# A change to a kernel

A Trainium2 kernel in Tile for eight cores. Each change is traced through the code before it is run; then its result is given, and at the end why.

## The inputs

From the reference program:

~~~python
D_MODEL = 1024
BATCH = 1
SEQ = 2048
DEPTH = 1
DEC_BATCH = 1
DEC_SEQ = 256
PAST_LEN = 128
MIX_WIDTH = D_MODEL
FNET_WIDTH = D_MODEL // 2
FNET_GROUPS = 4
FNET_GROUP_DIM = FNET_WIDTH // FNET_GROUPS
RET_WIDTH = MIX_WIDTH - FNET_WIDTH
RET_HEADS = 4
RET_HEAD_DIM = RET_WIDTH // RET_HEADS
D_FF = 4 * D_MODEL
CHUNK = 128
ROPE_BASE = 10000.0
EPS = 1e-6
N_MOD = 6
IN_WIDTH = FNET_WIDTH + 4 * RET_WIDTH
SPLITS = (FNET_WIDTH, FNET_WIDTH + RET_WIDTH, FNET_WIDTH + 2 * RET_WIDTH, FNET_WIDTH + 3 * RET_WIDTH)
DECAY_OFFSET_FWD = 0.0
DECAY_OFFSET_BWD = 0.5
kernel_name = "hymba_fnet_retnet_adaln_encoder"
_drawn_inputs = setup_float32
def setup_float32(seed: int = 0) -> dict:
    key = jax.random.key(0)
    ks = jax.random.split(key, 16)
    f32 = jnp.float32
    nrm = lambda k, shape, s: jax.random.normal(k, shape, f32) * s
    return {
        "x_prompt": nrm(ks[0], (BATCH, SEQ, D_MODEL), 1.0),
        "x_sample": nrm(ks[1], (DEC_BATCH, DEC_SEQ, D_MODEL), 1.0),
        "c_prompt": nrm(ks[2], (BATCH, D_MODEL), 1.0),
        "c_sample": nrm(ks[3], (DEC_BATCH, D_MODEL), 1.0),
        "ada_w": nrm(ks[4], (DEPTH, D_MODEL, N_MOD * D_MODEL), 0.5 * D_MODEL ** -0.5),
        "ada_b": nrm(ks[5], (DEPTH, N_MOD * D_MODEL), 0.02),
        "norm_mix": 1.0 + nrm(ks[6], (DEPTH, D_MODEL), 0.02),
        "w_in": nrm(ks[7], (DEPTH, D_MODEL, IN_WIDTH), D_MODEL ** -0.5),
        "w_fnet": nrm(ks[8], (DEPTH, FNET_GROUPS, FNET_GROUP_DIM, FNET_GROUP_DIM), FNET_GROUP_DIM ** -0.5),
        "w_out": nrm(ks[9], (DEPTH, MIX_WIDTH, D_MODEL), MIX_WIDTH ** -0.5),
        "norm_mlp": 1.0 + nrm(ks[10], (DEPTH, D_MODEL), 0.02),
        "w_mlp_in": nrm(ks[11], (DEPTH, D_MODEL, D_FF), D_MODEL ** -0.5),
        "w_mlp_out": nrm(ks[12], (DEPTH, D_FF, D_MODEL), D_FF ** -0.5),
        "norm_final": 1.0 + nrm(ks[13], (D_MODEL,), 0.02),
    }
def setup_float32(seed=0):
    import zlib
    import numpy as np
    out = dict(_drawn_inputs(seed))
    spreads = {}
    factors = {'norm_mix': 8.0, 'norm_mlp': 6.355, 'norm_final': 2.75}
    for name, (base, spread) in spreads.items():
        noise = np.random.default_rng([zlib.crc32(name.encode()), seed]).standard_normal(out[name].shape)
        drawn = base * np.exp(spread * noise) if base else spread * noise
        out[name] = __import__('jax').numpy.asarray(drawn.astype(out[name].dtype))
    for name, factor in factors.items():
        out[name] = (out[name] * factor).astype(out[name].dtype)
    return out
def setup_inputs():
    return {k: jnp.asarray(v).astype(jnp.bfloat16) for k, v in setup_float32(0).items()}
~~~

## The kernel

This version passes the check below. Parts that the changes do not touch are left out, as marked.

~~~python
import math
import numpy as np
import ml_dtypes
import concourse.bass as bass
import concourse.tile as tile
from concourse import mybir
from concourse.libnrt import PhysicalAddress, get_dma_mask_from_physical, logical_to_physical_core_id
BF = mybir.dt.bfloat16
F32 = mybir.dt.float32
ACT = mybir.ActivationFunctionType
ALU = mybir.AluOpType
AX = mybir.AxisListType
SP_, SS_ = 2048, 256
D = 1024
EPS = 1e-6
GROUPS = [list(range(8))]
_AX8 = ("core_a", "core_b", "hbm")
def input_shard_spec():
    return {
        "x_sample": (None, _AX8, None),
    }
def _bf(a):
    return np.ascontiguousarray(np.asarray(a, np.float32)).astype(ml_dtypes.bfloat16)
def _tables():
    T = {}
# ... lines 26 to 47 left out
    def rot(pos):
        ang = pos[..., None] * inv
        c, s = np.cos(ang), np.sin(ang)
        return np.stack([np.concatenate([c, c], -1), np.concatenate([-s, s], -1)], -2)
# ... lines 52 to 81 left out
def kernel(tc, ins, outs):
    nc = tc.nc
    T = {k: nc.inline_tensor(v, name="tab_" + k) for k, v in _tables().items()}
    V, S, G, PE = nc.vector, nc.scalar, nc.gpsimd, nc.tensor
    MULT, ADD, SUB = ALU.mult, ALU.add, ALU.subtract
    DEP = mybir.DependencyInfo(mybir.DependencyClass.Sync, mybir.DependencyReason.DATA)
    SCHED = mybir.DependencyInfo(mybir.DependencyClass.NoSync, mybir.DependencyReason.SCHED_ONLY)
    triggers = []
    def exchange(pairs, stream, after=None, **pat):
        outs_ = [o for o, _ in pairs]
        with tc.collective(replica_groups=GROUPS, shared_outs=outs_, sems=1, stream=stream) as cc:
            (recv,) = cc.sems
            inc = 0
            for o, i in pairs:
                inc += cc.remote_dma_broadcast_einops(o, i, remote_sem=recv, **pat)
                if after is not None:
                    tc.add_manual_dep(cc.last_trigger.ins, after.ins.name, DEP)
                if triggers:
                    tc.add_manual_dep(cc.last_trigger.ins, triggers[-1].ins.name, SCHED)
                triggers.append(cc.last_trigger)
            cc.wait_inc(recv, inc, acquire=outs_)
    def route(arm, rank):
        mine = arm.logical % 8
        node = arm.node_id_4
        me = logical_to_physical_core_id(arm.logical, node)
        peer = logical_to_physical_core_id(arm.logical - mine + rank, node)
        pa = PhysicalAddress.from_phys(peer, node_id=node)
        return pa.pnc, pa.rid, get_dma_mask_from_physical(me, peer)
    def to_rank0(pairs, bufs):
        count = len(pairs(1))
        with tc.collective(replica_groups=GROUPS, shared_outs=bufs, sems=count, stream="out") as cc:
            for arm in tc.SwitchCoreId([mybir.EngineType.Pool], n=128):
                mine = arm.logical % 8
                if mine == 0:
                    cc.wait_entry_barrier(synchronizes=bufs)
                    inc = 0
                    for r in range(1, 8):
                        me = logical_to_physical_core_id(arm.logical, arm.node_id_4)
                        peer = logical_to_physical_core_id(arm.logical + r, arm.node_id_4)
                        inc += get_dma_mask_from_physical(peer, me).bit_count()
                    for recv, (o, _, whole) in zip(cc.sems, pairs(1)):
                        cc.wait_inc(recv, inc, acquire=[whole])
                else:
                    pnc, rid, mask = route(arm, 0)
                    for recv, (o, i, _) in zip(cc.sems, pairs(mine)):
                        cc.remote_dma(o, i, remote_sem=recv, pid=pnc, routing_id=rid, dma_engine_mask=mask)
    bulk = []
    def load(out, in_, after=None, lag=2):
        d = nc.sync.dma_start(out=out, in_=in_)
        if after is not None:
            tc.add_manual_dep(d.ins, after.ins.name, DEP)
        if len(bulk) >= lag:
            tc.add_manual_dep(d.ins, bulk[-lag].ins.name, DEP)
        bulk.append(d)
        return d
    ORD = {mybir.EngineType.PE, mybir.EngineType.DVE, mybir.EngineType.Activation, mybir.EngineType.SP}
    with (tc.sbuf_pool(name="A", bufs=1) as A, tc.psum_pool(name="ps", bufs=1) as PSP,
          tc.manual_schedule(engines=ORD)):
        def mm(shape=(128, 512), dt=F32):
            return PSP.tile(list(shape), dt, name="mm", tag="mm", bufs=5)
        def trp(shape):
            return PSP.tile(list(shape), BF, name="tr", tag="tr", bufs=2)
        def small(shape):
            return PSP.tile(list(shape), F32, name="sm", tag="sm", bufs=1)
        def sb(name, shape, dt=BF, tag=None, bufs=1):
            return A.tile(list(shape), dt, name=name, tag=tag or name, bufs=bufs)
        def ring(name, shape=(128, 8, 512)):
            return A.tile(list(shape), BF, name=name, tag="w", bufs=11)
        def sl(name):
            return T[name][bass.ds(pid, 1)].squeeze(0)
        adaw = ins["ada_w"][0].rearrange("(k p) n -> p k n", p=128)
        winv = ins["w_in"][0].rearrange("(k p) n -> p k n", p=128)
# ... lines 154 to 158 left out
        S.preload_act_table_set("silu_and_others")
        win = [None] * 5
        win[0] = ring("win0")
        S.dma_start(out=win[0][:, 0:8:4, :], in_=winv[:, 0:8:4, 0:512])
        S.dma_start(out=craw[0:8, :], in_=ins["c_prompt"][0].rearrange("(k p) -> k p", p=128))
        S.dma_start(out=craw[8:16, :], in_=ins["c_sample"][0].rearrange("(k p) -> k p", p=128))
        graw = sb("graw", (56, 128))
        graw2 = sb("graw2", (16, 128))
        pid = nc.sync.partition_id()
        G.memset(identb[:], 0.0)
        G.affine_select(out=identb[:], in_=identb[:], compare_op=ALU.not_equal, fill=1.0, base=0,
                        pattern=[[-1, 128]], channel_multiplier=1)
        nc.sync.dma_start(out=adaA[:], in_=adaw[:, :, bass.ds(pid * 256, 256)])
        nc.sync.dma_start(out=xp[:, 0, :], in_=ins["x_prompt"][0][bass.ds(pid * 128, 128), :])
        nc.sync.dma_start(out=xp[:, 1, :], in_=ins["x_prompt"][0][bass.ds(pid * -128 + 1920, 128), :])
        nc.sync.dma_start(out=graw[8:56, :], in_=ins["ada_b"][0].rearrange("(k p) -> k p", p=128))
        nc.sync.dma_start(out=graw[0:8, :], in_=ins["norm_mix"][0].rearrange("(k p) -> k p", p=128))
        nc.sync.dma_start(out=xsm[:], in_=ins["x_sample"][0])
        load(win[0][:, 1:8:4, :], winv[:, 1:8:4, 0:512])
        eps = sb("eps", (128, 1), F32)
        V.memset(eps[:], EPS)
        onesb = sb("onesb", (128, 512))
        V.memset(onesb[:], 1.0)
        cT = sb("cT", (128, 8, 2, 32))
        V.memset(cT[:], 0.0)
        ssq = sb("ssq", (128, 5), F32)
        V.memset(ssq[:], 1.0)
        def warm(n, tag="mm", bufs=5):
            pw = PSP.tile([128, 512], F32, name="pw", tag=tag, bufs=bufs)
            for _ in range(n):
                PE.matmul(pw[:], lhsT=onesb[:, 0:128], rhs=onesb[:], start=True, stop=True)
        warm(8)
        csil = sb("csil", (16, 128))
        junk = sb("junk", (128, 1024), tag="rsq", bufs=2)
# ... lines 193 to 196 left out
        V.tensor_copy(cT[:, :, :, 0], pc[:].rearrange("p (c k) -> p k c", c=2))
        def mods_mm(wt, n, nm):
            pm = small([128, n])
            for k in range(8):
                for q in range(4):
                    PE.matmul(pm[q * 32:(q + 1) * 32, :], lhsT=cT[:, k, q // 2, :],
                              rhs=wt[:, k, (q % 2) * n:(q % 2 + 1) * n],
                              start=(k == 0), stop=(k == 7), skip_group_check=True)
            mo = sb("mo" + nm, (128, n))
            last = (S.copy if nm == "B" else V.tensor_copy)(mo[:], pm[:])
            mg = sb("mg" + nm, (4, 8, n), tag="st" if nm == "A" else "adaA")
            exchange([(mg[:], mo[0:128:32, :])], "m" + nm, repeat="R q f -> S q R f")
            return mg, last
        def mods_t(mg, n, bT, nm, pool=None):
            z = n // 128
            pt = pool((128, 8, z, 4), BF) if pool else trp([128, 8, z, 4])
            for r in range(8):
                for i in range(z):
                    PE.transpose(pt[:, r, i, :], mg[:, r, i * 128:(i + 1) * 128], identb[0:4, 0:4])
            mt = sb("mt" + nm, (128, 16 * z, 2), F32)
            for c in range(2):
                V.tensor_tensor(mt[:, :, c].rearrange("p (r h i) -> p r h i", r=8, h=2),
                                pt[:, :, :, 2 * c:2 * c + 2].rearrange("p r i h -> p r h i"),
                                bT.rearrange("p (r h i) -> p r h i", r=8, h=2), ADD)
            return mt
        xT = sb("xT", (128, 8, 288))
        hT = sb("hT", (128, 8, 288))
        dg = sb("dg", (128, 2, 128), tag="rt1", bufs=2)
        xns = sb("xns", (32, 1024), tag="xns")
        rawT = []
        def raw_t(t):
            pt = mm((128, 8, 128), BF)
            for k in range(8):
                PE.transpose(pt[:, k, :], xp[:, t, k * 128:(k + 1) * 128], identb[:])
            rawT.append(pt)
        junk2 = sb("junk2", (128, 1024), tag="rsq", bufs=2)
        lnv = sb("lnv", (128, 3), F32)
        rstd = sb("rstd", (128, 3), F32)
        def rst(t, P=128):
            S.activation(lnv[0:P, t:t + 1], ssq[0:P, t:t + 1], ACT.Ln, bias=eps[0:P, :], scale=1.0 / D)
            S.activation(rstd[0:P, t:t + 1], lnv[0:P, t:t + 1], ACT.Exp, scale=-0.5)
        mgA, moA = mods_mm(adaA, 128, "A")
        gT = sb("gT", (128, 72), F32)
        for a in (2, 3):
            load(win[0][:, a:8:4, :], winv[:, a:8:4, 0:512], after=moA, lag=9)
        raw_t(0)
        xt_ = [mm((128, 2, 2, 128)) for _ in range(4)]
        warm(2, "tr", 2)
        pg = trp((128, 56))
        PE.transpose(pg[:], graw[:], identb[0:56, 0:56])
        for t in range(2):
            V.scalar_tensor_tensor(junk2[:, 0:512], xp[:, t, 0:512], 1.0, xp[:, t, 0:512], MULT, MULT,
                                   accum_out=ssq[:, t:t + 1])
            S.activation(junk[:, 512:1024], xp[:, t, 512:1024], ACT.Square, accum_out=ssq[:, 3 + t:4 + t])
        V.tensor_tensor(ssq[:, 0:2], ssq[:, 0:2], ssq[:, 3:5], ADD)
        S.activation(lnv[:, 0:2], ssq[:, 0:2], ACT.Ln, bias=eps[:], scale=1.0 / D)
        S.activation(rstd[:, 0:2], lnv[:, 0:2], ACT.Exp, scale=-0.5)
        V.tensor_copy(gT[:, 0:56], pg[:])
        S.copy(xT[:, :, 0:128], rawT[0][:])
        warm(2, "tr", 2)
        mtA = mods_t(mgA, 128, gT[:, 8:24], "A")
        for t in range(2):
            V.tensor_scalar(dg[:, t, :], identb[:], rstd[:, t:t + 1], None, MULT)
        warm(1, "tr", 2)
        G1 = sb("G1", (128, 8, 2), F32)
        V.scalar_tensor_tensor(G1[:], mtA[:, 8:16, :], 1.0, gT[:, 0:8].unsqueeze(2).to_broadcast([128, 8, 2]), ADD, MULT)
        for b in (0, 2, 1, 3):
            for t in range(2):
                for k in range(2):
                    f0 = (2 * b + k) * 128
                    PE.matmul(xt_[b][:, k, t, :], lhsT=xp[:, t, f0:f0 + 128], rhs=dg[:, t, :], start=True, stop=True)
        def mod1(eng, dst, src, k, c):
            if eng is S:
                S.activation(dst, src, ACT.Identity, bias=mtA[:, k, c:c + 1], scale=G1[:, k, c:c + 1])
            else:
                V.tensor_scalar(dst, src, G1[:, k, c:c + 1], mtA[:, k, c:c + 1], MULT, ADD)
        for k in (0, 4, 1, 5, 2, 6, 3, 7):
            mod1(S if k >= 4 else V, hT[:, k, 0:256], xt_[k // 2][:, k % 2].rearrange("p t i -> p (t i)"), k, 0)
        S.activation(junk[0:32, :], xsm[:], ACT.Square, accum_out=ssq[0:32, 2:3])
        rst(2, 32)
        V.tensor_scalar(xns[:], xsm[:], rstd[0:32, 2:3], None, MULT)
        win1a = []
        def loadw(i, lag=2):
            win[i] = ring(f"win{i}")
            for a in range(2):
                d = load(win[i][:, a * 4:a * 4 + 4, :], winv[:, a * 4:a * 4 + 4, i * 512:(i + 1) * 512],
                         lag=lag if a == 0 else 2)
                if i == 1:
                    win1a.append(d)
        def cst(name, shape, dt=BF, src=None):
            t = sb("c_" + name, shape, dt)
            nc.sync.dma_start(out=t[:], in_=src if src is not None else T[name][:])
            return t
        loadw(2, 4)
        rot = cst("rot", (128, 2, 2, 128), src=sl("rot"))
        rots = cst("rots", (32, 2, 128), src=sl("rots"))
        zeta = cst("zeta", (128, 2, 2, 4), src=sl("zeta"))
        nc.sync.dma_start(out=graw2[0:8, :], in_=ins["norm_mlp"][0].rearrange("(k p) -> k p", p=128))
        nc.sync.dma_start(out=graw2[8:16, :], in_=ins["norm_final"][:].rearrange("(k p) -> k p", p=128))
        zetaf = sb("zetaf", (128, 8), F32)
        V.tensor_copy(zetaf[:].rearrange("p (t h) -> p t h", t=2), zeta[:, :, 1, :])
        loadw(3)
        gam = cst("gam", (128, 1), F32, src=sl("gam"))
        cs = cst("cs", (128, 2, 128))
        wf = cst("wf", (128, 4, 128), src=ins["w_fnet"][0].rearrange("g c d -> c g d"))
        loadw(1)
        loadw(4)
        dft_ = ring("dft", (128, 4096))
        load(dft_[:, 0:2080], sl("dft"))
        dft = dft_[:, 0:2080].rearrange("p (c f) -> p c f", c=8)
        mxt = ring("mxt", (128, 4096))
        load(mxt[:, 0:512], T["mask"][:].rearrange("p h i -> p (h i)"))
        load(mxt[:, 512:2560], sl("xi"), lag=3)
        mask = mxt[:, 0:512].rearrange("p (h i) -> p h i", h=4)
        xi = mxt[:, 512:2560].rearrange("p (a h i) -> p a h i", a=2, h=4)
        dfts = cst("dfts", (128, 2, 64), src=sl("dfts"))
        masks = cst("masks", (128, 256), src=sl("masks"))
        adaB = ring("adaB", (128, 8, 512))
        for a in range(2):
            load(adaB[:, a * 4:a * 4 + 4, :], adaw[:, a * 4:a * 4 + 4, bass.ds(pid * 512 + 2048, 512)])
        woutv = ins["w_out"][0].rearrange("(k p) n -> p k n", p=128)
        wout, wout_loads = [], []
        for i in range(2):
            wout.append(ring(f"wout{i}"))
            for a in range(2):
                wout_loads.append((wout[i][:, a * 4:a * 4 + 4, :], woutv[:, a * 4:a * 4 + 4, i * 512:(i + 1) * 512]))
# ... lines 323 to 327 left out
        def proj(i, t):
            ps = mm()
            for j, k in enumerate((0, 4, 1, 5, 2, 6, 3, 7)):
                PE.matmul(ps[:], lhsT=hT[:, k, t * 128:(t + 1) * 128], rhs=win[i][:, k, :],
                          start=(j == 0), stop=(j == 7))
            return ps
        def rotary(dst, src, cosb, sina, sinb, P, nm, E=V, ops=None):
            t1 = sb("rt1" + nm, (P, 4, 128), tag="rt1", bufs=2)
            t2 = sb("rt2" + nm, (P, 4, 2, 64), tag="rt2", bufs=2)
            s4 = src.rearrange("p (h z d) -> p h z d", h=4, z=2)
            todo = [
                (t1[:], src.rearrange("p (h d) -> p h d", h=4), cosb.unsqueeze(1).to_broadcast([P, 4, 128]), MULT),
                (t2[:, :, 0, :], s4[:, :, 1, :], sina.unsqueeze(1).to_broadcast([P, 4, 64]), MULT),
                (t2[:, :, 1, :], s4[:, :, 0, :], sinb.unsqueeze(1).to_broadcast([P, 4, 64]), MULT),
                (dst, t1[:].rearrange("p h d -> p (h d)"), t2[:].rearrange("p h z d -> p (h z d)"), ADD)]
            for args in todo:
                if ops is None:
                    E.tensor_tensor(*args)
                else:
                    ops.append(lambda args=args: E.tensor_tensor(*args))
        ug = sb("ug", (128, 8, 2, 512), tag="big")
        S.copy(u[:, 0, :], proj(0, 0)[:])
        raw_t(1)
        S.copy(u[:, 1, :], proj(0, 1)[:])
        pt2 = trp([128, 8, 32])
        for k in range(8):
            PE.transpose(pt2[:, k, :], xns[:, k * 128:(k + 1) * 128], identb[0:32, 0:32])
        exchange([(ug[:], u[:])], "u", after=win1a[0], repeat="R p t f -> S p R t f")
        for k in range(8):
            mod1(V, hT[:, k, 256:288], pt2[:, k, :], k, 1)
        for t in range(2):
            raw = sb(f"rawk{t}", (128, 512), tag="raw", bufs=2)
            S.copy(raw[:], proj(2, t)[:])
            rotary(kr[:, t, :], raw[:], rot[:, t, 0, :], rot[:, t, 1, 0:64], rot[:, t, 1, 64:128], 128, f"k{t}")
            if t == 1:
                S.copy(xT[:, :, 128:256], rawT[1][:])
        pt = trp([128, 8, 32])
        for k in range(8):
            PE.transpose(pt[:, k, :], xsm[:, k * 128:(k + 1) * 128], identb[0:32, 0:32])
        S.copy(xT[:, :, 256:288], pt[:])
        pg = trp([128, 16])
        PE.transpose(pg[:], graw2[:], identb[0:16, 0:16])
        V.tensor_copy(gT[:, 56:72], pg[:])
        vz = sb("vz", (128, 2, 2, 512), tag="xp")
        for t in range(2):
            S.copy(v[:, t, :], proj(3, t)[:])
            V.tensor_tensor(vz[:, t, 0, :].rearrange("p (h e) -> p h e", h=4),
                            v[:, t, :].rearrange("p (h e) -> p h e", h=4),
                            zeta[:, t, 0, :].unsqueeze(2).to_broadcast([128, 4, 128]), MULT)
            for h in range(4):
                S.activation(vz[:, t, 1, h * 128:(h + 1) * 128], v[:, t, h * 128:(h + 1) * 128], ACT.Copy,
                             scale=zetaf[:, t * 4 + h:t * 4 + h + 1])
        rawq = [sb(f"rawq{t}", (128, 512), tag="raw", bufs=2) for t in range(2)]
        def rotary_ops(t):
            ops = []
            rotary(qr[:, t, :], rawq[t][:], rot[:, t, 0, :], rot[:, t, 1, 0:64], rot[:, t, 1, 64:128], 128, f"q{t}",
                   ops=ops)
            return ops
        def rotary_q(t):
            for op in rotary_ops(t):
                op()
# ... lines 389 to 393 left out
        def uo_op(c):
            V.tensor_tensor(ulo[:, c], ulo[:, c], uhi[:, c], SUB)
# ... lines 396 to 435 left out
        rotary(sp[:, 3, :], raws[:, 1, :], rots[:, 0, :], rots[:, 1, 0:64], rots[:, 1, 64:128], 32, "qs", G)
        def qk_t(src):
            pt = trp([128, 4, 2, 128])
            for t in range(2):
                for h in range(4):
                    PE.transpose(pt[:, h, t, :], src[:, t, h * 128:(h + 1) * 128], identb[:])
            return pt
        kTs = sb("kTs", (128, 4, 2, 128), tag="raws")
        qTs = sb("qTs", (128, 4, 32))
        def sample_t():
            pt = trp([128, 4, 2, 128])
            for jc in range(2):
                for h in range(4):
                    PE.transpose(pt[:, h, jc, :], sgv[:, jc, 1, h * 128:(h + 1) * 128], identb[:])
            S.copy(kTs[:], pt[:])
            pt = trp([128, 4, 32])
            for h in range(4):
                PE.transpose(pt[:, h, :], sp[:, 3, h * 128:(h + 1) * 128], identb[0:32, 0:32])
            S.copy(qTs[:], pt[:])
        kT = sb("kT", (128, 4, 2, 128), tag="rsq", bufs=2)
        qT = sb("qT", (128, 4, 256))
        cdw = sb("cdw", (128, 3, 4, 128))
        pkt = qk_t(kr)
        pcd = []
        for i in range(2):
            pcd.append(mm())
            PE.matmul(pcd[i][:], lhsT=cs[:, i, :], rhs=wf[:].rearrange("c g d -> c (g d)"), start=True, stop=True)
        S.preload_act_table_set("silu_and_others")
        S.copy(kT[:], pkt[:])
        pid_a = nc.partition_id(engines=[mybir.EngineType.SP, mybir.EngineType.Activation])
        sgl = sb("sgl", (128, 4, 288))
        for m in range(4):
            ps = mm()
            for k in range(8):
                PE.matmul(ps[:, 0:288], lhsT=win[4][:, k, m * 128:(m + 1) * 128], rhs=hT[:, k, :],
                          start=(k == 0), stop=(k == 7))
            S.activation(sgl[:, m, :], ps[:, 0:288], ACT.Silu)
            if m < 2:
                S.copy(cdw[:, m].rearrange("p g d -> p (g d)"), pcd[m][:])
            if m == 1:
                pqt = qk_t(qr)
                S.copy(qT[:].rearrange("p h (t i) -> p h t i", t=2), pqt[:])
            if m == 2:
                S.activation(cdw[:, 2].rearrange("p g d -> p (g d)"), pcd[1][:], ACT.Copy, scale=-1.0)
        S.preload_act_table_set("natural_log_exp_and_others")
        for i, (o, src) in enumerate(wout_loads):
            load(o, src, after=scan_op if i == 0 else None)
        wmiv = ins["w_mlp_in"][0].rearrange("(k p) n -> p k n", p=128)
        wmov = ins["w_mlp_out"][0].rearrange("(k p) n -> p k n", p=128)
        wmi, wmo = [], []
        for i in range(8):
            wmi.append(ring(f"wmi{i}"))
            load(wmi[i][:], wmiv[:, :, i * 512:(i + 1) * 512])
        for i in range(8):
            wmo.append(ring(f"wmo{i}", (128, 4, 1024)))
            load(wmo[i][:], wmov[:, i * 4:(i + 1) * 4, :])
        mixT = sb("mixT", (128, 8, 288))
        qx = sb("qx", (128, 2, 4, 256), tag="xp")
        for dr in range(2):
            (G if dr else V).tensor_tensor(qx[:, dr], qT[:], xi[:, dr], MULT)
        def rnorm_a(ps, P, nm):
            sq = sb("rsq" + nm, (P, 512), F32, tag="rsq", bufs=2)
            S.activation(sq[:], ps[0:P, :], ACT.Square)
            s1 = sb("rs1" + nm, (P, 4), F32, tag="rs1", bufs=3)
            V.tensor_reduce(s1[:], sq[:].rearrange("p (h e) -> p h e", h=4), AX.X, ADD)
            return ps, P, nm, s1
        def rnorm_b(st_):
            ps, P, nm, s1 = st_
            s2 = sb("rs2" + nm, (P, 4), F32, tag="rs2", bufs=3)
            S.activation(s2[:], s1[:], ACT.Ln, bias=eps[0:P, :], scale=1.0 / 128)
            s3 = sb("rs3" + nm, (P, 4), F32, tag="rs3", bufs=3)
            S.activation(s3[:], s2[:], ACT.Exp, scale=-0.5)
            rn = sb("rn" + nm, (P, 4, 128), tag="rn", bufs=3)
            V.tensor_tensor(rn[:], ps[0:P, :].rearrange("p (h e) -> p h e", h=4),
                            s3[:].unsqueeze(2).to_broadcast([P, 4, 128]), MULT)
            return rn
        PQ = sb("PQ", (128, 2304))
        PQ0, PQ1 = (PQ[:, t * 1024:t * 1024 + 1024].rearrange("p (g z k) -> p g z k", g=4, z=2) for t in range(2))
        PQs = PQ[:, 2048:2304].rearrange("p (g z k) -> p g z k", g=4, z=2)
        def fnet_half(ps, g, par):
            for c in range(8):
                PE.matmul(ps[:, par * 130:(par + 1) * 130], lhsT=(ulo if par else ue)[:, c, g * 128:(g + 1) * 128],
                          rhs=dft[:, c, par * 130:(par + 1) * 130], start=(c == 0), stop=(c == 7))
        def fnet_evac(ps, g):
            f = ps[:, 0:260].rearrange("p (a z m) -> p z m a", a=2, z=2)
            S.copy(PQ0[:, g].rearrange("p z (m a) -> p z m a", a=2), f[:, :, 0:64, :])
            base = ps[:, 0:260]
            src = bass.AP(base.tensor, base.offset + 64, [list(base.ap[0]), [65, 2], [-1, 64], [129, 2]])
            V.tensor_copy(PQ1[:, g].rearrange("p z (n a) -> p z n a", a=2), src)
        def fnet_dft(g):
            ps = mm()
            fnet_half(ps, g, 0)
            fnet_half(ps, g, 1)
            fnet_evac(ps, g)
        def fnet_sample():
            ps = mm((128, 4, 2, 32))
            for g in range(4):
                for jc in range(2):
                    PE.matmul(ps[:, g].rearrange("p z k -> p (z k)"), lhsT=sgv[:, jc, 0, g * 128:(g + 1) * 128],
                              rhs=dfts[:, jc, :], start=(jc == 0), stop=(jc == 1))
            S.copy(PQs, ps[:])
        def fnet_w(g):
            ps = mm()
            for lo, hi, src, w in ((0, 128, PQ0, 1), (128, 256, PQ1, 2), (256, 288, PQs, 1)):
                for z in range(2):
                    PE.matmul(ps[:, lo:hi], lhsT=cdw[:, w if z else 0, g, :], rhs=src[:, g, z, :],
                              start=(z == 0), stop=(z == 1))
            S.copy(mixT[:, g, :], ps[:, 0:288])
# ... lines 544 to 550 left out
        def uo_half(g):
            fnet_half(psf[g], g, 1)
            fnet_evac(psf[g], g)
# ... lines 554 to 557 left out
        mgB, _ = mods_mm(adaB, 256, "B")
        pss = PSP.tile([128, 2, 4, 32], F32, name="pss", tag="tr", bufs=2)
# ... lines 560 to 580 left out
        def rn_t(rn, P, lo):
            pt = trp([128, 4, P])
            for h in range(4):
                PE.transpose(pt[:, h, :], rn[:, h, :], identb[0:P, 0:P])
            V.tensor_tensor(mixT[:, 4:8, lo:lo + P], pt[:], sgl[:, :, lo:lo + P], MULT)
        ps = mm()
# ... lines 587 to 599 left out
        G2 = sb("G2", (128, 8, 2), F32)
        V.scalar_tensor_tensor(G2[:], mtB[:, 16:24, :], 1.0, gT[:, 56:64].unsqueeze(2).to_broadcast([128, 8, 2]), ADD, MULT)
        for g in range(2, 4):
            fnet_w(g)
        rn2 = rnorm_b(rss)
        gdiag = sb("gdiag", (128, 8, 128), tag="u")
        def parts(lo, hi):
            if lo < 256:
                yield lo, min(hi, 256), 0
            if hi > 256:
                yield max(lo, 256), hi, 1
        def resid(dst, ps, base, gate, m, lo, hi):
            for a, b, c in parts(lo, hi):
                V.scalar_tensor_tensor(dst[:, m, a:b], ps[:, a - lo:b - lo], gate[:, m, c:c + 1], base[:, m, a:b],
                                       MULT, ADD)
        x1T = sb("x1T", (128, 8, 288), tag="hT")
        x2T = sb("x2T", (128, 8, 288), tag="PQ")
        h2T = sb("h2T", (128, 8, 288), tag="ue")
        aT = sb("aT", (128, 32, 288), tag="big")
        ys = []
        korder = [0, 1, 4, 5, 6, 7, 2, 3]
        fill = []
        def flush(n=99):
            for _ in range(min(n, len(fill))):
                fill.pop(0)()
        def w_out(lo, hi, first=None):
            n = hi - lo
            box = []
            pre = {}
            def some(m, js):
                if m not in pre:
                    pre[m] = mm()
                for j in js:
                    k = korder[j]
                    PE.matmul(pre[m][:, 0:n], lhsT=wout[m // 4][:, k, (m % 4) * 128:(m % 4 + 1) * 128],
                              rhs=mixT[:, k, lo:hi], start=(j == 0), stop=(j == 7))
            for m in range(8):
                some(m, range(8))
                if first and m == 4:
                    first()
                ps = pre[m]
                flush(2 if len(fill) > 3 else 0)
                resid(x1T, ps, xT, gt1, m, lo, hi)
                sq = sb(f"sq{lo}{m}", (128, n), tag="sq", bufs=4)
                (V if lo == 0 else G).tensor_tensor(sq[:], x1T[:, m, lo:hi], x1T[:, m, lo:hi], MULT)
                def stat(sq=sq, m=m):
                    if m == 0:
                        box.append(small([128, n]))
                    PE.matmul(box[0][:], lhsT=onesb[:, 0:128], rhs=sq[:], start=(m == 0), stop=(m == 7))
                fill.append(stat)
            def norm():
                ln = sb(f"ln{lo}", (128, n), F32, tag="ln", bufs=2)
                S.activation(ln[:], box[0][:], ACT.Ln, bias=eps[:], scale=1.0 / D)
                rs = sb(f"rs{lo}", (128, n), tag="rs", bufs=2)
                S.activation(rs[:], ln[:], ACT.Exp, scale=-0.5)
                tmp = sb(f"tmp{lo}", (128, 8, n), tag="s4a")
                box.append(tmp)
                V.tensor_tensor(tmp[:], x1T[:, :, lo:hi], rs[:].unsqueeze(1).to_broadcast([128, 8, n]), MULT)
            def mod(k):
                for a, b, c in parts(lo, hi):
                    if lo == 0 and k % 4 != 2:
                        S.activation(h2T[:, k, a:b], box[1][:, k, a - lo:b - lo], ACT.Identity,
                                     bias=sh2[:, k, c:c + 1], scale=G2[:, k, c:c + 1])
                    else:
                        V.tensor_scalar(h2T[:, k, a:b], box[1][:, k, a - lo:b - lo], G2[:, k, c:c + 1],
                                        sh2[:, k, c:c + 1], MULT, ADD)
            fill.append(norm)
            for k in range(8):
                fill.append(lambda k=k: mod(k))
        def mlp_in(lo, hi, m0, m1):
            n = hi - lo
            for m in range(m0, m1):
                ps = mm()
                for k in range(8):
                    PE.matmul(ps[:, 0:n], lhsT=wmi[m // 4][:, k, (m % 4) * 128:(m % 4 + 1) * 128],
                              rhs=h2T[:, k, lo:hi], start=(k == 0), stop=(k == 7))
                rl = sb(f"rl{lo}{m}", (128, n), tag="rl", bufs=3)
                S.activation(rl[:], ps[:, 0:n], ACT.Relu)
                V.tensor_tensor(aT[:, m, lo:hi], rl[:], rl[:], MULT)
                flush(2)
        def mlp_out(lo, hi, nm):
# ... lines 681 to 683 left out
            for m in range(8):
                ps = mm()
                for k in range(32):
# ... lines 687 to 690 left out
                    if m == 0 and k == 24:
                        flush()
                resid(x2T, ps, x1T, gt2, m, lo, hi)
                V.tensor_tensor(sqo[:, m, :], x2T[:, m, lo:hi], x2T[:, m, lo:hi], MULT)
                def stat(m=m):
                    if m == 0:
                        box.append(small([n, 1]))
                    PE.matmul(box[0][:], lhsT=sqo[:, m, :], rhs=onesb[:, 0:1], start=(m == 0), stop=(m == 7))
                fill.append(stat)
            def half(h):
                py = PSP.tile([n, 512], F32, name="py", tag="tr", bufs=2)
                for k in range(4):
                    PE.matmul(py[:, k * 128:(k + 1) * 128], lhsT=x2T[:, h * 4 + k, lo:hi], rhs=gdiag[:, h * 4 + k, :],
                              start=True, stop=True)
                return py
            def fin():
                ln = sb(f"fl{nm}", (n, 1), F32)
                S.activation(ln[:], box[0][:], ACT.Ln, bias=eps[0:n, :], scale=1.0 / D)
                rs = sb(f"fr{nm}", (n, 1), F32)
                S.activation(rs[:], ln[:], ACT.Exp, scale=-0.5)
                y = sb(f"y{nm}", (n, 2, 512), tag={"a": "st", "b": "pso", "c": "kr"}[nm])
                py = [half(0), half(1)]
                S.activation(y[:, 0, :], py[0][:], ACT.Copy, scale=rs[:])
                V.tensor_scalar(y[:, 1, :], py[1][:], rs[:], None, MULT)
                ys.append((y, lo, hi))
            fill.append(fin)
        def late_t():
            rn_t(rn2, 32, 256)
        w_out(0, 128, late_t)
        w_out(128, 288)
        mlp_in(0, 128, 0, 12)
        for k in range(8):
            fill.append(lambda k=k: V.tensor_scalar(gdiag[:, k, :], identb[:], gT[:, 64 + k:65 + k], None, MULT))
        mlp_in(128, 288, 0, 12)
        mlp_in(0, 288, 12, 32)
        flush()
        mlp_out(0, 128, "a")
        mlp_out(128, 240, "b")
        mlp_out(240, 288, "c")
        flush()
        ga = [ring(f"ga{h}") for h in range(2)]
        gb = [ring("gb0"), sb("gb1", (128, 8, 512), tag="ue")]
        gc = sb("gc", (128, 3, 1024), tag="sg_")
        ya, yb, yc = (y for y, _, _ in ys)
        def pairs(r):
            out = []
            for h in range(2):
                out.append((ga[h][:, r, :], ya[:, h, :], ga[h][:, 1:8, :]))
            for h in range(2):
                out.append((gb[h][0:112, 7 - r, :], yb[:, h, :], gb[h][0:112, 0:7, :]))
            for h in range(2):
                hs = slice(h * 512, h * 512 + 512)
                p0 = 16 * (7 - r)
                out.append((gc[p0:p0 + 16, 0, hs], yc[0:16, h, :], gc[:, 0, hs]))
                q = 32 * (r % 4)
                out.append((gc[q:q + 32, 1 + r // 4, hs], yc[16:48, h, :], gc[:, 1:3, hs]))
            return out
        to_rank0(pairs, [ga[0][:], ga[1][:], gb[0][:], gb[1][:], gc[:]])
        oa = outs[0][0][0:1024, :].rearrange("(r q) d -> q r d", q=128)
        ob = outs[0][0][1024:2048, :].rearrange("(r q) d -> q r d", q=128)
        oc = outs[0][0][1024:2048, :].rearrange("(r q) d -> r q d", q=128)
        o1 = outs[1][0]
        def last_store(eng, h):
            hs = slice(h * 512, h * 512 + 512)
            return [eng.dma_start(out=oc[0:7, 112:128, hs], in_=gc[0:112, 0, hs]),
                    eng.dma_start(out=o1[32:128, hs], in_=gc[32:128, 1, hs]),
                    eng.dma_start(out=o1[128:256, hs], in_=gc[:, 2, hs])]
        with tc.If(pid_a == 0):
            nc.sync.dma_start(out=oa[:, 0, :], in_=ya[:].rearrange("p h f -> p (h f)"))
            for h in range(2):
                nc.sync.dma_start(out=oa[:, 1:8, h * 512:h * 512 + 512], in_=ga[h][:, 1:8, :])
            nc.sync.dma_start(out=ob[0:112, 7, :], in_=yb[:].rearrange("p h f -> p (h f)"))
            for h in range(2):
                gbd = nc.sync.dma_start(out=ob[0:112, 0:7, h * 512:h * 512 + 512], in_=gb[h][0:112, 0:7, :])
            nc.sync.dma_start(out=outs[0][0][2032:2048, :], in_=yc[0:16].rearrange("p h f -> p (h f)"))
            nc.sync.dma_start(out=o1[0:32, :], in_=yc[16:48].rearrange("p h f -> p (h f)"))
            last_store(nc.sync, 0)
            for d in last_store(S, 1):
                tc.add_manual_dep(d.ins, gbd.ins.name, DEP)
~~~

## The check

Each version is built for the chip and then run in the instruction-level simulator with its race detector on. The run must end, and the outputs must be finite and agree with the reference within bounds. A version can fail by a data race, a semaphore race, a deadlock, NaN or inf, wrong values, a read of memory that it has not written, or a refusal by the build. The simulator fills memory that was never written with NaN and refuses most reads of bytes that still belong to an earlier tile. Tile gives a tile its slot at its first write; tiles of one tag take their slots in the order in which the code first writes them, while other ready work may be reordered; a deadlock over slots is found when the kernel is built.

## Change 1, to the kernel above

~~~diff
--- before.py
+++ after.py
@@ -119,12 +119,13 @@
                         me = logical_to_physical_core_id(arm.logical, arm.node_id_4)
                         peer = logical_to_physical_core_id(arm.logical + r, arm.node_id_4)
                         inc += get_dma_mask_from_physical(peer, me).bit_count()
-                    for recv, (o, _, whole) in zip(cc.sems, pairs(1)):
-                        cc.wait_inc(recv, inc, acquire=[whole])
+                    for recv, (parts_, whole) in zip(cc.sems, pairs(1)):
+                        cc.wait_inc(recv, inc * len(parts_), acquire=[whole])
                 else:
                     pnc, rid, mask = route(arm, 0)
-                    for recv, (o, i, _) in zip(cc.sems, pairs(mine)):
-                        cc.remote_dma(o, i, remote_sem=recv, pid=pnc, routing_id=rid, dma_engine_mask=mask)
+                    for recv, (parts_, _) in zip(cc.sems, pairs(mine)):
+                        for o, i in parts_:
+                            cc.remote_dma(o, i, remote_sem=recv, pid=pnc, routing_id=rid, dma_engine_mask=mask)
     bulk = []
     def load(out, in_, after=None, lag=2):
         d = nc.sync.dma_start(out=out, in_=in_)
@@ -174,7 +175,10 @@
         nc.sync.dma_start(out=graw[8:56, :], in_=ins["ada_b"][0].rearrange("(k p) -> k p", p=128))
         nc.sync.dma_start(out=graw[0:8, :], in_=ins["norm_mix"][0].rearrange("(k p) -> k p", p=128))
         nc.sync.dma_start(out=xsm[:], in_=ins["x_sample"][0])
-        load(win[0][:, 1:8:4, :], winv[:, 1:8:4, 0:512])
+        cs = sb("c_cs", (128, 2, 128))
+        nc.sync.dma_start(out=cs[:], in_=T["cs"][:])
+        wf = sb("c_wf", (128, 4, 128))
+        nc.sync.dma_start(out=wf[:], in_=ins["w_fnet"][0].rearrange("g c d -> c g d"))
         eps = sb("eps", (128, 1), F32)
         V.memset(eps[:], EPS)
         onesb = sb("onesb", (128, 512))
@@ -225,7 +229,7 @@
         xns = sb("xns", (32, 1024), tag="xns")
         rawT = []
         def raw_t(t):
-            pt = mm((128, 8, 128), BF)
+            pt = PSP.tile([128, 8, 128], BF, name="rawt", tag="sm", bufs=1) if t else mm((128, 8, 128), BF)
             for k in range(8):
                 PE.transpose(pt[:, k, :], xp[:, t, k * 128:(k + 1) * 128], identb[:])
             rawT.append(pt)
@@ -237,7 +241,7 @@
             S.activation(rstd[0:P, t:t + 1], lnv[0:P, t:t + 1], ACT.Exp, scale=-0.5)
         mgA, moA = mods_mm(adaA, 128, "A")
         gT = sb("gT", (128, 72), F32)
-        for a in (2, 3):
+        for a in (1, 2, 3):
             load(win[0][:, a:8:4, :], winv[:, a:8:4, 0:512], after=moA, lag=9)
         raw_t(0)
         xt_ = [mm((128, 2, 2, 128)) for _ in range(4)]
@@ -252,12 +256,17 @@
         S.activation(lnv[:, 0:2], ssq[:, 0:2], ACT.Ln, bias=eps[:], scale=1.0 / D)
         S.activation(rstd[:, 0:2], lnv[:, 0:2], ACT.Exp, scale=-0.5)
         V.tensor_copy(gT[:, 0:56], pg[:])
+        raw_t(1)
         S.copy(xT[:, :, 0:128], rawT[0][:])
         warm(2, "tr", 2)
         mtA = mods_t(mgA, 128, gT[:, 8:24], "A")
         for t in range(2):
             V.tensor_scalar(dg[:, t, :], identb[:], rstd[:, t:t + 1], None, MULT)
-        warm(1, "tr", 2)
+        cdw = sb("cdw", (128, 3, 4, 128))
+        pcd = []
+        for i in range(2):
+            pcd.append(PSP.tile([128, 512], F32, name="pcd", tag="tr", bufs=2))
+            PE.matmul(pcd[i][:], lhsT=cs[:, i, :], rhs=wf[:].rearrange("c g d -> c (g d)"), start=True, stop=True)
         G1 = sb("G1", (128, 8, 2), F32)
         V.scalar_tensor_tensor(G1[:], mtA[:, 8:16, :], 1.0, gT[:, 0:8].unsqueeze(2).to_broadcast([128, 8, 2]), ADD, MULT)
         for b in (0, 2, 1, 3):
@@ -274,7 +283,11 @@
             mod1(S if k >= 4 else V, hT[:, k, 0:256], xt_[k // 2][:, k % 2].rearrange("p t i -> p (t i)"), k, 0)
         S.activation(junk[0:32, :], xsm[:], ACT.Square, accum_out=ssq[0:32, 2:3])
         rst(2, 32)
+        V.tensor_copy(xT[:, :, 128:256], rawT[1][:])
+        V.tensor_copy(cdw[:, 0].rearrange("p g d -> p (g d)"), pcd[0][:])
         V.tensor_scalar(xns[:], xsm[:], rstd[0:32, 2:3], None, MULT)
+        for i in (1, 2):
+            V.tensor_scalar(cdw[:, i].rearrange("p g d -> p (g d)"), pcd[1][:], 1.0 if i == 1 else -1.0, None, MULT)
         win1a = []
         def loadw(i, lag=2):
             win[i] = ring(f"win{i}")
@@ -297,8 +310,6 @@
         V.tensor_copy(zetaf[:].rearrange("p (t h) -> p t h", t=2), zeta[:, :, 1, :])
         loadw(3)
         gam = cst("gam", (128, 1), F32, src=sl("gam"))
-        cs = cst("cs", (128, 2, 128))
-        wf = cst("wf", (128, 4, 128), src=ins["w_fnet"][0].rearrange("g c d -> c g d"))
         loadw(1)
         loadw(4)
         dft_ = ring("dft", (128, 4096))
@@ -347,7 +358,6 @@
                     ops.append(lambda args=args: E.tensor_tensor(*args))
         ug = sb("ug", (128, 8, 2, 512), tag="big")
         S.copy(u[:, 0, :], proj(0, 0)[:])
-        raw_t(1)
         S.copy(u[:, 1, :], proj(0, 1)[:])
         pt2 = trp([128, 8, 32])
         for k in range(8):
@@ -359,8 +369,6 @@
             raw = sb(f"rawk{t}", (128, 512), tag="raw", bufs=2)
             S.copy(raw[:], proj(2, t)[:])
             rotary(kr[:, t, :], raw[:], rot[:, t, 0, :], rot[:, t, 1, 0:64], rot[:, t, 1, 64:128], 128, f"k{t}")
-            if t == 1:
-                S.copy(xT[:, :, 128:256], rawT[1][:])
         pt = trp([128, 8, 32])
         for k in range(8):
             PE.transpose(pt[:, k, :], xsm[:, k * 128:(k + 1) * 128], identb[0:32, 0:32])
@@ -454,12 +462,7 @@
             S.copy(qTs[:], pt[:])
         kT = sb("kT", (128, 4, 2, 128), tag="rsq", bufs=2)
         qT = sb("qT", (128, 4, 256))
-        cdw = sb("cdw", (128, 3, 4, 128))
         pkt = qk_t(kr)
-        pcd = []
-        for i in range(2):
-            pcd.append(mm())
-            PE.matmul(pcd[i][:], lhsT=cs[:, i, :], rhs=wf[:].rearrange("c g d -> c (g d)"), start=True, stop=True)
         S.preload_act_table_set("silu_and_others")
         S.copy(kT[:], pkt[:])
         pid_a = nc.partition_id(engines=[mybir.EngineType.SP, mybir.EngineType.Activation])
@@ -470,13 +473,9 @@
                 PE.matmul(ps[:, 0:288], lhsT=win[4][:, k, m * 128:(m + 1) * 128], rhs=hT[:, k, :],
                           start=(k == 0), stop=(k == 7))
             S.activation(sgl[:, m, :], ps[:, 0:288], ACT.Silu)
-            if m < 2:
-                S.copy(cdw[:, m].rearrange("p g d -> p (g d)"), pcd[m][:])
             if m == 1:
                 pqt = qk_t(qr)
                 S.copy(qT[:].rearrange("p h (t i) -> p h t i", t=2), pqt[:])
-            if m == 2:
-                S.activation(cdw[:, 2].rearrange("p g d -> p (g d)"), pcd[1][:], ACT.Copy, scale=-1.0)
         S.preload_act_table_set("natural_log_exp_and_others")
         for i, (o, src) in enumerate(wout_loads):
             load(o, src, after=scan_op if i == 0 else None)
@@ -610,8 +609,11 @@
                 yield max(lo, 256), hi, 1
         def resid(dst, ps, base, gate, m, lo, hi):
             for a, b, c in parts(lo, hi):
-                V.scalar_tensor_tensor(dst[:, m, a:b], ps[:, a - lo:b - lo], gate[:, m, c:c + 1], base[:, m, a:b],
-                                       MULT, ADD)
+                o, p_, b_ = dst[:, m, a:b], ps[:, a - lo:b - lo], base[:, m, a:b]
+                if c and dst is x2T:
+                    o = o.rearrange("p (z i) -> p i z", z=2)
+                    p_, b_ = (t.rearrange("p (i z) -> p i z", z=2) for t in (p_, b_))
+                V.scalar_tensor_tensor(o, p_, gate[:, m, c:c + 1], b_, MULT, ADD)
         x1T = sb("x1T", (128, 8, 288), tag="hT")
         x2T = sb("x2T", (128, 8, 288), tag="PQ")
         h2T = sb("h2T", (128, 8, 288), tag="ue")
@@ -638,15 +640,20 @@
                 if first and m == 4:
                     first()
                 ps = pre[m]
-                flush(2 if len(fill) > 3 else 0)
+                flush(2 if len(fill) > 3 else 1 if m == 6 else 0)
                 resid(x1T, ps, xT, gt1, m, lo, hi)
-                sq = sb(f"sq{lo}{m}", (128, n), tag="sq", bufs=4)
+                sq = sb(f"sq{lo}{m}", (128, n), tag="sq", bufs=5)
                 (V if lo == 0 else G).tensor_tensor(sq[:], x1T[:, m, lo:hi], x1T[:, m, lo:hi], MULT)
-                def stat(sq=sq, m=m):
-                    if m == 0:
+                if m % 4 == 0:
+                    acc = sq
+                else:
+                    G.tensor_tensor(acc[:], acc[:], sq[:], ADD)
+                def stat(sq=acc, m=m):
+                    if m == 3:
                         box.append(small([128, n]))
-                    PE.matmul(box[0][:], lhsT=onesb[:, 0:128], rhs=sq[:], start=(m == 0), stop=(m == 7))
-                fill.append(stat)
+                    PE.matmul(box[0][:], lhsT=onesb[:, 0:128], rhs=sq[:], start=(m == 3), stop=(m == 7))
+                if m % 4 == 3:
+                    fill.append(stat)
             def norm():
                 ln = sb(f"ln{lo}", (128, n), F32, tag="ln", bufs=2)
                 S.activation(ln[:], box[0][:], ACT.Ln, bias=eps[:], scale=1.0 / D)
@@ -710,8 +717,9 @@
                 S.activation(rs[:], ln[:], ACT.Exp, scale=-0.5)
                 y = sb(f"y{nm}", (n, 2, 512), tag={"a": "st", "b": "pso", "c": "kr"}[nm])
                 py = [half(0), half(1)]
-                S.activation(y[:, 0, :], py[0][:], ACT.Copy, scale=rs[:])
-                V.tensor_scalar(y[:, 1, :], py[1][:], rs[:], None, MULT)
+                for a, b in (((0, 256), (256, 512)) if nm == "c" else ((0, 512),)):
+                    S.activation(y[:, 0, a:b], py[0][:, a:b], ACT.Copy, scale=rs[:])
+                    V.tensor_scalar(y[:, 1, a:b], py[1][:, a:b], rs[:], None, MULT)
                 ys.append((y, lo, hi))
             fill.append(fin)
         def late_t():
@@ -735,26 +743,26 @@
         def pairs(r):
             out = []
             for h in range(2):
-                out.append((ga[h][:, r, :], ya[:, h, :], ga[h][:, 1:8, :]))
+                out.append(([(ga[h][:, r, :], ya[:, h, :])], ga[h][:, 1:8, :]))
             for h in range(2):
-                out.append((gb[h][0:112, 7 - r, :], yb[:, h, :], gb[h][0:112, 0:7, :]))
-            for h in range(2):
-                hs = slice(h * 512, h * 512 + 512)
-                p0 = 16 * (7 - r)
-                out.append((gc[p0:p0 + 16, 0, hs], yc[0:16, h, :], gc[:, 0, hs]))
-                q = 32 * (r % 4)
-                out.append((gc[q:q + 32, 1 + r // 4, hs], yc[16:48, h, :], gc[:, 1:3, hs]))
+                out.append(([(gb[h][0:112, 7 - r, :], yb[:, h, :])], gb[h][0:112, 0:7, :]))
+            p0 = 16 * (r - 1)
+            for q in (0, 2, 1, 3):
+                qs = slice(q * 256, q * 256 + 256)
+                src = yc[:, q // 2, q % 2 * 256:q % 2 * 256 + 256]
+                out.append(([(gc[112 - 16 * r:128 - 16 * r, 0, qs], src[0:16]), (gc[p0:p0 + 16, 1, qs], src[16:32]),
+                             (gc[p0:p0 + 16, 2, qs], src[32:48])], gc[0:112, :, qs]))
             return out
         to_rank0(pairs, [ga[0][:], ga[1][:], gb[0][:], gb[1][:], gc[:]])
         oa = outs[0][0][0:1024, :].rearrange("(r q) d -> q r d", q=128)
         ob = outs[0][0][1024:2048, :].rearrange("(r q) d -> q r d", q=128)
         oc = outs[0][0][1024:2048, :].rearrange("(r q) d -> r q d", q=128)
         o1 = outs[1][0]
-        def last_store(eng, h):
-            hs = slice(h * 512, h * 512 + 512)
-            return [eng.dma_start(out=oc[0:7, 112:128, hs], in_=gc[0:112, 0, hs]),
-                    eng.dma_start(out=o1[32:128, hs], in_=gc[32:128, 1, hs]),
-                    eng.dma_start(out=o1[128:256, hs], in_=gc[:, 2, hs])]
+        def last_store(eng, q):
+            qs = slice(q * 256, q * 256 + 256)
+            return [eng.dma_start(out=oc[0:7, 112:128, qs], in_=gc[0:112, 0, qs]),
+                    eng.dma_start(out=o1[32:256, qs].rearrange("(p a) d -> p a d", a=2),
+                                  in_=gc[0:112, 1:3, qs])]
         with tc.If(pid_a == 0):
             nc.sync.dma_start(out=oa[:, 0, :], in_=ya[:].rearrange("p h f -> p (h f)"))
             for h in range(2):
@@ -762,8 +770,9 @@
             nc.sync.dma_start(out=ob[0:112, 7, :], in_=yb[:].rearrange("p h f -> p (h f)"))
             for h in range(2):
                 gbd = nc.sync.dma_start(out=ob[0:112, 0:7, h * 512:h * 512 + 512], in_=gb[h][0:112, 0:7, :])
-            nc.sync.dma_start(out=outs[0][0][2032:2048, :], in_=yc[0:16].rearrange("p h f -> p (h f)"))
-            nc.sync.dma_start(out=o1[0:32, :], in_=yc[16:48].rearrange("p h f -> p (h f)"))
+            for d in ([S.dma_start(out=outs[0][0][2032:2048, :], in_=yc[0:16].rearrange("p h f -> p (h f)")),
+                       S.dma_start(out=o1[0:32, :].rearrange("(i z) d -> z i d", z=2), in_=yc[16:48].rearrange("p h f -> p (h f)"))]
+                      + last_store(S, 2) + last_store(S, 3)):
+                tc.add_manual_dep(d.ins, gbd.ins.name, SCHED)
             last_store(nc.sync, 0)
-            for d in last_store(S, 1):
-                tc.add_manual_dep(d.ins, gbd.ins.name, DEP)
+            last_store(nc.sync, 1)
~~~

### Trace

1. The hunks in diff order.
   - `to_rank0`: each `pairs` entry becomes a list of parts plus one region; the wait becomes `inc * len(parts_)`.
   - Prologue: `cs` and `wf` are loaded early, and the `win[0]` load of k=1,5 leaves.
   - `raw_t(1)` takes tag "sm".
   - The `win[0]` load of k=1,5 returns in the `moA` loop.
   - `raw_t(1)`, `cdw` and `pcd` move up; `pcd` goes to tag "tr".
   - V now copies `xT[:, :, 128:256]` and `cdw`.
   - The old `cst`, `raw_t(1)`, `xT`, `cdw` and `pcd` lines go.
   - `resid` permutes sample columns of `x2T`.
   - `w_out`: `sq` bufs 5, squares summed on G, one `stat` per four m, a new flush rule.
   - `fin`: column halves for "c".
   - `pairs`, `last_store` and the final stores get a new layout of `gc`.

2. Semaphores in `to_rank0`. `len(pairs(1))` was 2+2+4 = 8 and is now 2+2+4 = 8, so `cc.sems` still zips one to one. For an output of `gc`, each of seven senders issues three `remote_dma` on one semaphore, and rank 0 waits for `inc * 3`. The sum is met only when all 21 have landed. For `ga` and `gb` the factor is 1. Counts agree.

3. Do the parts stay inside the acquired region `gc[0:112, :, qs]`? For r=1, `112-16r` gives 96:112 and `p0` = 0; for r=4, 48:64 and 48:64; for r=7, 0:16 and 96:112. All lie within 0:112, and the four `qs` are disjoint 256-column ranges.

4. Does the sample row order come back? In `resid`, `o` takes position z*16+i and `p_`, `b_` take 2i+z, so `yc` row 16+i holds token 2i and row 32+i holds token 2i+1. These land in `gc[16(r-1)+i, 1]` and `[.., 2]`. The store `(p a) d -> p a d` puts `gc[p, 1+a]` at row 32+2p+a = 32r+2i+a. The local store with `(i z) d -> z i d` sends row z*16+i to 2i+z. The [2,16,1024] against [32,1024] shapes resemble the existing `oc[0:7, 112:128, hs]` against `gc[0:112, 0, hs]`, with equal element counts in equal order. Base `x1T` is unpermuted and is read as 2i+z, which matches. Rows agree.

5. The final stores drop a DEP for a SCHED edge on `gbd`. Could that lose a needed wait? The S stores read `yc` and `gc` and write rows that `gbd` does not touch (rows 112:128 of each 128-row block, and `o1`). Data edges on `yc` and the acquired `gc` remain.

6. Early loads. `cs` and `wf` keep the shapes, tags and sources that `cst` gave them, and are written before the `pcd` matmuls. The k=1,5 slice of `win[0]` is now loaded after `moA`; its first reader is `proj(0, 0)`, later in the code. `bulk` holds 3 entries when `loadw(2, 4)` begins, as before.

7. PSUM slots: 5 "mm" + 2 "tr" + 1 "sm" = 8 banks. `rawt` is 8*128*2 = 2048 bytes, one bank. It takes "sm" after `pm` of "A" is released by `moA`, and V's copy to `xT` releases it. In "tr" the order is warm, `pg`, warm, `pt` of `mods_t`, `pcd[0]`, `pcd[1]`; the last needs the `mtA` adds on V, which need only earlier PE transposes. V then needs the `xt_` matmuls, which follow `pcd` on PE and need `dg`, issued before. The next visible "tr" tile, `pt2`, waits for V's `cdw` copies, whose inputs come from PE work ahead of it. Can a cycle form here? No later PE result feeds those copies.

8. `cdw`: index 0 from `pcd[0]`, 1 from `pcd[1]`, 2 from its negation, as in the removed lines. V reads one PSUM tensor and writes SBUF, which is legal.

9. `w_out` statistics. `acc` is `sq` of m=0 or m=4; G adds the next three. The `stat` of m=3 opens `box[0]` with `start=(m == 3)`, that of m=7 closes it. G works only on SBUF, where it may. With 5 slots, `sq4` takes the fifth and `sq5` waits for the add of m=1.

10. The flush queue, run by hand from `fill = []`. In `w_out(0, 128, late_t)`, `fill` is empty for m=0..3, then holds `stat3`. At m=4 and 5 nothing is popped; at m=6 one is popped (`stat3`). After m=7: [stat7, norm, mod0..mod7], 10 entries.

11. Does `w_out(128, 288)` drain all eight `mod`? At m=0 the length is 10 > 3: `stat7` and `norm` go, 8 left. No `stat` is appended, since `m % 4 == 3` fails. m=1: mod0, mod1 go, 6 left. m=2: mod2, mod3 go, 4 left. m=3: 4 > 3, mod4 and mod5 go, 2 left, then the second call's `stat3` is appended: [mod6, mod7, stat3']. m=4 and m=5: length 3 is not above 3, pop 0. m=6: pop 1, mod6. m=7: length 2, pop 0. At the end `fill` is [mod7, stat3', stat7', norm', mod0'..mod7'], and the first call's mod7 has not been issued.

12. The same count with the old rule: the first call ended with 13 entries [s4..s7, norm, mod0..mod7], and one `stat` per m kept the length above 3, so m=0 popped s4,s5, m=1 s6,s7, m=2 norm,mod0, and m=6 popped mod7. All eight were issued before `mlp_in`.

13. The next line is `mlp_in(0, 128, 0, 12)`. At m=0 it issues `rhs=h2T[:, k, lo:hi]` for k=0..7, and `flush(2)` comes only after that. So the k=7 matmul reads `h2T[:, 7, 0:128]` before the code writes it; mod7 is emitted only by the flush after m=0. Does anything else write those bytes? The only writers of `h2T` are the `mod` closures, and the other call's cover columns 128:288. A dependency tracked from program order makes mod7 follow the matmul, so no reordering repairs it. `h2T` has its slot from mod0's write, with tag "ue" previously holding the `ue` tile, so the bytes at k=7 are that tile's leftovers or unwritten.

14. Weighing: the layout, semaphore counts and slot moves close. The queue drain does not, and it fails on every schedule, since `w_out`, `flush` and `mlp_in` are printed in full. Omitted parts of `mlp_out` come later. Wrong values or NaN would only be consequences of that read. The forecast is a read of bytes of `h2T` not yet written, in the first `mlp_in` output tile.

Verdict before the run: it reads memory that it has not written, or goes out of bounds (chance of passing: 3 in 100).

### Result

The version read memory that it had not written, or went out of bounds.

~~~text
concourse.bass_interp.WorkerFailure: Worker process crashed during simulation: 1 (exit code 1), 2 (exit code 1), 3 (exit code 1), 4 (exit code 1), 5 (exit code 1), 6 (exit code 1), 7 (exit code 1), 8 (exit code 1)
Worker 1 raised RuntimeError: Attempt to read data for sbuf tensor h2T_1029 (id: 129) accessed memory that's potentially conflicting with
- ue_474 (line 148, id: 66)
(The other workers' errors are in this exception's `raised`, and on stderr.)
~~~

## Trying a fix

Steps 11 and 13 found this fault. The message names `h2T_1029`, read while bytes still belong to `ue_474`, the earlier tile of tag "ue": the unwritten k=7 slice. The guard `len(fill) > 3` must admit length 3, so that `mod7` precedes `mlp_in`.

~~~diff
--- before.py
+++ after.py
@@ -641,5 +641,5 @@
                     first()
                 ps = pre[m]
-                flush(2 if len(fill) > 3 else 1 if m == 6 else 0)
+                flush(2 if len(fill) > 2 else 1 if m == 6 else 0)
                 resid(x1T, ps, xT, gt1, m, lo, hi)
                 sq = sb(f"sq{lo}{m}", (128, n), tag="sq", bufs=5)
~~~

The first call still pops only its first `stat`, at m=6, and ends with 10 entries. In the second call m=3 leaves mod6, mod7 and the new `stat`; m=4 pops both mods, and m=6 pops that `stat`, whose `small` tile follows the first `norm`. Ten entries then drain over five flushes of `mlp_in(0, 128, 0, 12)`, before columns 128:288 are read. No slot or space is added. The remaining risk is a hidden fault in the new `gc` layout or PSUM moves. Chance of passing: 87 in 100.

The patched version passed the check.

The run confirms that popping at length 3 is enough: mod6 and mod7 leave at m=4 of the second `w_out`, ahead of `mlp_in`. It cures the fault and gives up no part of the change. No second fault showed in the simulator; the patched version was not run on a chip. The `gc` layout and PSUM moves passed with the rest but were not tested alone.

## Why change 1 failed

The deciding rule is that Tile records dependencies from the accesses in the order in which the code emits them. A writer popped from `fill` after its reader is made to follow that reader. One `stat` per m kept the queue above 3 until mod7 had left; `if m % 4 == 3` removed that margin.

A chip would be harmed as well (not run): the matmul would multiply leftover bytes into `aT[:, 0, 0:128]`.

The trace in hindsight. The forecast before the first run was right, and the cause was reached. Steps 10, 11 and 13 decided it, and their counts hold on recount, as does step 12's older queue of 13.

Step 7 is false in "need only earlier PE transposes": the `mtA` adds also read `gT[:, 8:24]`, which `V.tensor_copy(gT[:, 0:56], pg[:])` writes. That copy precedes them on V, so the step's conclusion stands.

Step 13's doubt "that tile's leftovers or unwritten" is settled by the message in favour of the earlier tile. The trace named no second fault, and no deciding line was left out. The patched version alters only the flush line, so in the simulator the slot moves, semaphore counts and row layout that the trace closed did not fail.

To carry over. When a change alters how many closures enter a deferred queue that is drained by its length, count pops and appends per iteration and confirm every writer is emitted before the first line that reads its bytes.
